# A change to a kernel

A Trainium2 kernel in Tile for eight cores. Each change is traced through the code before it is run; then its result is given, and at the end why.

## The inputs

From the reference program:

~~~python
D_MODEL = 1024
BATCH = 1
SEQ = 1024
DEPTH = 1
CHUNK = 64
HG_HEADS = 8
HG_DK = 64
HG_DV = 64
HG_WIDTH = HG_HEADS * HG_DK
CONV_WIDTH = 512
CONV_K = 3
N_BRANCH = 2
PEER_HEADS = 8
PEER_NKEYS = 128
PEER_N = PEER_NKEYS * PEER_NKEYS
PEER_QDIM = 256
PEER_HALF = PEER_QDIM // 2
PEER_TOPK = 16
PEER_BLOCK = 128
EPS = 1e-6
IN_SPLITS = [HG_WIDTH] * 4 + [CONV_WIDTH] * 3 + [N_BRANCH * D_MODEL]
IN_COLS = sum(IN_SPLITS)
kernel_name = "hybrid_hgrn2_shortconv_peer_block"
_drawn_inputs = setup_float32
def setup_float32(seed: int = 0) -> dict:
    key = jax.random.key(0)
    ks = jax.random.split(key, 18)
    f32 = jnp.float32
    nrm = lambda k, shape, scale: jax.random.normal(k, shape, f32) * scale
    gain = lambda k, shape: 1.0 + 0.02 * jax.random.normal(k, shape, f32)
    return {
        "x": jax.random.normal(ks[0], (BATCH, SEQ, D_MODEL), f32),
        "norm_mix_g": gain(ks[1], (DEPTH, D_MODEL)),
        "w_in": nrm(ks[2], (DEPTH, D_MODEL, IN_COLS), D_MODEL ** -0.5),
        "hg_lb_logits": nrm(ks[3], (DEPTH + 1, HG_WIDTH), 0.1),
        "hg_out_norm_g": gain(ks[4], (DEPTH, HG_WIDTH)),
        "conv_w": nrm(ks[5], (DEPTH, CONV_K, CONV_WIDTH), CONV_K ** -0.5),
        "w_branch_hg": nrm(ks[6], (DEPTH, HG_WIDTH, D_MODEL), HG_WIDTH ** -0.5),
        "w_branch_conv": nrm(ks[7], (DEPTH, CONV_WIDTH, D_MODEL), CONV_WIDTH ** -0.5),
        "w_out": nrm(ks[8], (DEPTH, D_MODEL, D_MODEL), D_MODEL ** -0.5),
        "norm_ffn_g": gain(ks[9], (DEPTH, D_MODEL)),
        "peer_w_query": nrm(ks[10], (DEPTH, D_MODEL, PEER_HEADS * PEER_QDIM), D_MODEL ** -0.5),
        "peer_keys1": nrm(ks[11], (DEPTH, PEER_HEADS, PEER_NKEYS, PEER_HALF), PEER_HALF ** -0.5),
        "peer_keys2": nrm(ks[12], (DEPTH, PEER_HEADS, PEER_NKEYS, PEER_HALF), PEER_HALF ** -0.5),
        "peer_u": nrm(ks[13], (DEPTH, PEER_N, D_MODEL), D_MODEL ** -0.5),
        "peer_v": nrm(ks[14], (DEPTH, PEER_N, D_MODEL), PEER_HEADS ** -0.5),
        "norm_final_g": gain(ks[15], (D_MODEL,)),
    }
def setup_float32(seed=0):
    import zlib
    import numpy as np
    out = dict(_drawn_inputs(seed))
    spreads = {}
    factors = {'hg_lb_logits': 4.449,
     'hg_out_norm_g': 11.979,
     'norm_final_g': 23.435,
     'norm_ffn_g': 10.985}
    for name, (base, spread) in spreads.items():
        noise = np.random.default_rng([zlib.crc32(name.encode()), seed]).standard_normal(out[name].shape)
        drawn = base * np.exp(spread * noise) if base else spread * noise
        out[name] = __import__('jax').numpy.asarray(drawn.astype(out[name].dtype))
    for name, factor in factors.items():
        out[name] = (out[name] * factor).astype(out[name].dtype)
    return out
def setup_inputs():
    return {k: jnp.asarray(v).astype(jnp.bfloat16) for k, v in setup_float32(0).items()}
~~~

## The kernel

This version passes the check below. Parts that the changes do not touch are left out, as marked.

~~~python
import contextlib
import numpy as np
import ml_dtypes
import concourse.bass as bass
from concourse import mybir
from concourse.kernels.custom_comms.mesh import (
    tile_mesh_allgather_device,
    tile_mesh_alltoall_device,
    tile_mesh_reducescatter_device,
)
F32 = mybir.dt.float32
F16 = mybir.dt.float16
BF = mybir.dt.bfloat16
I32 = mybir.dt.int32
AF = mybir.ActivationFunctionType
ALU = mybir.AluOpType
AX = mybir.AxisListType
ALL8 = ("core_a", "core_b", "hbm")
GROUPS = [list(range(8))]
EPS = 1e-6
TG = 16
def input_shard_spec():
    return {
        "x": (None, ALL8, None),
        "peer_u": (None, ALL8, None),
        "peer_v": (None, ALL8, None),
        "conv_w": (None, None, ALL8),
        "hg_lb_logits": (None, ALL8),
        "hg_out_norm_g": (None, ALL8),
    }
def kernel(tc, ins, outs):
# ... lines 32 to 39 left out
    masks = np.concatenate([np.tile(m_cross, (1, 4)), np.tile(m_diag, (1, 4))], axis=1).astype(np.uint16)
# ... lines 41 to 43 left out
    c_iotaE = nc.inline_tensor(np.tile(np.repeat(np.arange(128, dtype=np.float16), TG)[None], (128, 1)), name="c_iotaE")
    c_iota512 = nc.inline_tensor(np.tile(np.arange(128, dtype=np.int32)[None], (128, 4)), name="c_iota4")
    c_iotaA = nc.inline_tensor(np.tile(np.repeat(np.arange(16, dtype=np.float16), 16)[None], (128, 1)), name="c_iotaA")
    na = [16 // (a + 1) for a in range(16)]
    offs = np.concatenate([[0], np.cumsum(na)])
    NCAND = int(offs[-1])
    code = np.concatenate([[a * 16 + b for b in range(na[a])] for a in range(16)]).astype(np.int32)
    c_code = nc.inline_tensor(np.tile(code[None], (128, 8)), name="c_code")
# ... lines 52 to 54 left out
    c_blk = nc.inline_tensor(np.kron(np.eye(32), np.ones((4, 4))).astype(np.float32), name="c_blk")
    c_avg = nc.inline_tensor((np.kron(np.eye(2), np.ones((64, 64))) / 64).astype(ml_dtypes.bfloat16), name="c_avg")
    es = contextlib.ExitStack()
    with es:
        cst = es.enter_context(tc.sbuf_pool(name="cst", bufs=1))
        big = es.enter_context(tc.sbuf_pool(name="big", bufs=1))
        p1 = contextlib.ExitStack()
        w1 = p1.enter_context(tc.sbuf_pool(name="w1", bufs=1))
        hp = contextlib.ExitStack()
        H = hp.enter_context(tc.sbuf_pool(name="hg", bufs=1, side="right"))
        pps = contextlib.ExitStack()
        ps = pps.enter_context(tc.psum_pool(name="ps1", bufs=5))
        ptu_pool = pps.enter_context(tc.psum_pool(name="ptu1", bufs=2))
        pst = pps.enter_context(tc.psum_pool(name="pst1", bufs=1))
        win = ins["w_in"]
        x2 = big.tile([128, 1024], F32, name="x2")
        h2own = big.tile([128, 8, 128], F16, name="h2own")
        kT = big.tile([128, 16, 128], BF, name="kT")
        xo = w1.tile([128, 1024], BF, name="xo")
        nc.sync.dma_start(out=xo[:], in_=ins["x"][0, :, :])
        def load_const(src, shape, dt, pool=cst, eng=None):
            t = pool.tile(shape, dt, name=src.name + "_sb")
            (eng or nc.sync).dma_start(out=t[:], in_=src[:, :])
            return t
        nc.scalar.preload_act_table_set("sigmoid_and_others")
        rows = cst.tile([14, 128], BF, name="rows")
        nc.vector.memset(rows[:], 0.0)
        nc.scalar.dma_start(out=rows[0:8, :], in_=ins["norm_mix_g"][0, :].rearrange("(a p) -> a p", p=128))
        idf = load_const(c_idf, [128, 128], F16, eng=nc.scalar)
        idb = load_const(c_idb, [128, 128], BF)
        nc.sync.dma_start(out=rows[8:10, 0:64], in_=ins["hg_lb_logits"][:, :])
        nc.sync.dma_start(out=rows[10:11, 0:64], in_=ins["hg_out_norm_g"][:, :])
        nc.sync.dma_start(out=rows[11:14, 64:128], in_=ins["conv_w"][0, :, :])
        wc = w1.tile([128, 8, 448], BF, name="wc")
        for j, o in ((0, 512), (1, 3072), (6, 1024), (2, 0), (3, 2560), (4, 1536), (5, 2048)):
            nc.sync.dma_start(
                out=wc[:, :, j * 64:(j + 1) * 64],
                in_=win[0, :, bass.ds(pid * 64 + o, 64)].rearrange("(k p) n -> p k n", p=128),
            )
        mhalf = cst.tile([128, 1], F32, name="mhalf")
        nc.gpsimd.memset(mhalf[:], -0.5)
        def rsqrt(dst, src, eps, rr=slice(0, 128), eng=nc.gpsimd):
            eng.tensor_scalar(dst, src, eps, None, ALU.add)
            nc.gpsimd.tensor_tensor(dst, dst, mhalf[rr, :], ALU.pow)
        cols = cst.tile([128, 14], F32, name="cols")
        ss = cst.tile([128, 1], F32, name="ss")
        junk = w1.tile([128, 1024], BF, name="junk")
        nc.scalar.activation(junk[:], xo[:], AF.Square, scale=1.0 / 32, accum_out=ss[:])
        rsqrt(ss[:], ss[:], EPS)
        xn = w1.tile([128, 1024], F16, name="xn", tag="mg")
        nc.vector.tensor_scalar(xn[:], xo[:], ss[:], None, ALU.mult)
        pt = ptu_pool.tile([128, 16], BF, name="pt_rows", tag="tu")
        nc.tensor.transpose(pt[:, 0:14], rows[:], idb[0:14, 0:14])
        nc.vector.tensor_copy(cols[:], pt[:, 0:14])
        hTs = [big.tile([128, 8, 4, 128], F16, name="hT%d" % a, tag="hT%d" % a) for a in range(2)]
        hTo = w1.tile([128, 8, 128], F16, name="hTo")
        with tc.collective(replica_groups=GROUPS, shared_outs=[t[:] for t in hTs], sems=2) as cc:
            for a in range(2):
                pt = ptu_pool.tile([128, 4, 128], F16, name="pt_x", tag="tu")
                for k in range(4):
                    nc.tensor.transpose(pt[:, k, :], xn[:, (a * 4 + k) * 128:(a * 4 + k + 1) * 128], idf[:])
                hto_inst = nc.vector.tensor_mul(hTo[:, a * 4:a * 4 + 4, :], pt[:], cols[:, a * 4:a * 4 + 4].unsqueeze(2).to_broadcast([128, 4, 128]))
                cc.remote_dma_broadcast_einops(hTs[a][:].rearrange("p r k t -> p r (k t)"), hTo[:, a * 4:a * 4 + 4, :].rearrange("p k t -> p (k t)"),
                                               remote_sem=cc.sems[a], repeat="R p f -> S p R f")
            for a in range(2):
                cc.wait_inc(cc.sems[a], 16, acquire=[hTs[a][:]])
        hTk = lambda k, sl: hTs[k // 4][:, sl, k % 4, :]
        def after(inst, dep):
            tc.add_manual_dep(inst.ins, dep.ins.name, mybir.DependencyInfo(mybir.DependencyClass.Sync, mybir.DependencyReason.DATA),
                              reason="order")
        wg = big.tile([128, 8, 2048], BF, name="wg", tag="UT")
        rst_sb = load_const(c_rst, [128, 512], F32, H)
        avg = load_const(c_avg, [128, 128], BF, H)
        masks_sb = load_const(c_masks, [128, 1024], mybir.dt.uint16, H)
        for k in range(8):
            i_ = nc.sync.dma_start(out=wg[:, k, :], in_=win[0, k * 128:(k + 1) * 128, 3584:5632])
            after(i_, hto_inst)
        wab = w1.tile([128, 8, 1024], BF, name="wab")
        wo = w1.tile([128, 8, 1024], BF, name="wo")
        for q in range(4):
            rs_ = slice(q * 2, q * 2 + 2)
            nc.sync.dma_start(out=wab[0:64, rs_, :], in_=ins["w_branch_hg"][0].rearrange("(r p) n -> p r n", p=64)[:, rs_, :])
            nc.sync.dma_start(out=wab[64:128, rs_, :], in_=ins["w_branch_conv"][0].rearrange("(r p) n -> p r n", p=64)[:, rs_, :])
        for q in range(4):
            rs_ = slice(q * 2, q * 2 + 2)
            nc.sync.dma_start(out=wo[:, rs_, :], in_=ins["w_out"][0].rearrange("(k p) n -> p k n", p=128)[:, rs_, :])
        gff = w1.tile([128, 1024], BF, name="gff")
        gfin = cst.tile([128, 256], BF, name="gfin")
        gfi = ins["norm_final_g"][:]
        nc.sync.dma_start(out=gff[:], in_=ins["norm_ffn_g"][0, :].partition_broadcast(128))
        iota4 = load_const(c_iota512, [128, 512], I32)
        iotaA = load_const(c_iotaA, [128, 256], F16)
        codes = load_const(c_code, [128, 8 * NCAND], I32)
        iotaE = load_const(c_iotaE, [128, 128 * TG], F16)
        nc.sync.dma_start(out=gfin[:], in_=bass.AP(tensor=gfi.tensor, offset=gfi.offset, ap=[[0, 32], [256, 4], [1, 256]]))
        blk = load_const(c_blk, [128, 128], F32)
        lb = cst.tile([128, 4], F32, name="lb")
        nc.vector.tensor_sub(lb[0:64, 0:1], cols[0:64, 8:9], cols[0:64, 9:10])
        nc.scalar.activation(lb[0:64, 1:2], lb[0:64, 0:1], AF.Sigmoid)
        nc.scalar.activation(lb[0:64, 2:3], lb[0:64, 0:1], AF.Sigmoid, scale=-1.0)
        nc.vector.tensor_scalar(lb[0:64, 3:4], lb[0:64, 2:3], -1.0, None, ALU.mult)
        nc.vector.tensor_copy(lb[64:128, :], lb[0:64, :])
        gh = cst.tile([128, 1], F32, name="gh")
        nc.vector.tensor_scalar(gh[0:64, :], cols[0:64, 10:11], 0.5, None, ALU.mult)
        nc.vector.tensor_copy(gh[64:128, :], gh[0:64, :])
        qs = H.tile([128, 512], F32, name="qs")
        sg = H.tile([128, 512], F32, name="sg", tag="T1")
        tq = H.tile([128, 512], F32, name="tq", tag="T2")
        gc = H.tile([64, 1024], F32, name="gc")
        chs = H.tile([128, 1024], F16, name="chs")
        ccs = H.tile([128, 1024], F16, name="ccs")
        u = H.tile([128, 1026], F16, name="u")
        v = H.tile([128, 8, 64], F16, name="v")
        vm = H.tile([128, 8, 4, 64], F16, name="vm")
        PT = H.tile([128, 8, 128], F16, name="PT")
        Y = w1.tile([128, 8, 128], F16, name="Y", tag="Y")
        Yr = w1.tile([128, 8, 128], F16, name="Yr", tag="Yr")
        zer = cst.tile([128, 64], F16, name="zer")
        px = cst.tile([128, 17], F32, name="px")
        dw = cst.tile([128, 3, 64], F16, name="dw")
        nc.gpsimd.memset(u[64:128, 0:2], 0.0)
        nc.gpsimd.memset(vm[:], 0.0)
        nc.gpsimd.memset(PT[:], 0.0)
        epsb = cst.tile([128, 1], F32, name="epsb")
        nc.gpsimd.memset(epsb[:], EPS * 256.0)
        nc.gpsimd.memset(zer[:], 0.0)
        nc.gpsimd.memset(px[:, 0:1], 1.0)
        for j in range(3):
            nc.vector.tensor_scalar(dw[64:128, j, :], idf[64:128, 64:128], cols[64:128, 11 + j:12 + j], None, ALU.mult)
        def proj(c0, n, p=None, ks=range(8)):
            p = p or ps.tile([128, 512], F32, name="p_proj", tag="mm")
            for k in ks:
                nc.tensor.matmul(p[:], wc[:, k, c0:c0 + 128], hTk(k, slice(n * 4, (n + 1) * 4)), start=(k == 0), stop=(k == 7))
            return p
        pf = [proj(0, n, None, range(4)) for n in range(2)]
# ... lines 190 to 192 left out
        lf = H.tile([128, 512], F32, name="lf", tag="T0")
        kk = H.tile([128, 512], F32, name="kk")
        b = H.tile([128, 512], F32, name="b")
# ... lines 196 to 200 left out
        eb = H.tile([128, 512], F32, name="eb")
        d1 = H.tile([128, 512], F32, name="d1", tag="T3")
        d2 = H.tile([128, 512], F32, name="d2", tag="T4")
        d3 = H.tile([128, 512], F32, name="d3", tag="T1")
        e3 = H.tile([128, 512], F32, name="e3", tag="T5")
        qe = H.tile([128, 512], F16, name="qe")
        qf = H.tile([128, 512], F16, name="qf")
        kd = H.tile([128, 512], F16, name="kd")
        q1 = H.tile([128, 512], F16, name="q1")
        k1 = H.tile([128, 512], F16, name="k1")
        q2 = H.tile([128, 512], F32, name="q2", tag="T0")
        k2 = H.tile([128, 512], F32, name="k2", tag="T2")
        pv = ps.tile([128, 512], F32, name="p_v", tag="mm")
# ... lines 214 to 230 left out
        kdT = H.tile([128, 4, 2, 64], F16, name="kdT")
        ptk = pst.tile([128, 4, 128], F16, name="ptk", tag="tp")
# ... lines 233 to 235 left out
        for n in range(2):
            r0 = n * 64
            sl = slice(n * 512, (n + 1) * 512)
            pq = proj(128, n)
            nc.scalar.activation(tq[r0:r0 + 64, :], pq[0:64, :], AF.Tanh, scale=0.5)
            nc.vector.scalar_tensor_tensor(qs[r0:r0 + 64, :], tq[r0:r0 + 64, :], 1.0, pq[0:64, :], ALU.add, ALU.mult)
            nc.scalar.copy(ccs[64:128, sl], pq[64:128, :])
        nc.scalar.activation(eb[:], b[:], AF.Exp)
        nc.vector.tensor_mul(q2[:], qs[:], e3[:])
        nc.vector.tensor_mul(k2[:], kk[:], d3[:])
        dec = H.tile([128, 32, 16], F32, name="dec")
        ebl = eb[:].rearrange("p (c t) -> p c t", t=32)[:, :, 31]
        d2v = d2[:].rearrange("p (c t) -> p c t", t=32)
        bm = b32[:, :, 15:16].to_broadcast([128, 16, 16])
        nc.gpsimd.tensor_sub(d2v[:, :, 0:16], bm, b32[:, :, 0:16])
        nc.gpsimd.tensor_sub(d2v[:, :, 16:32], b32[:, :, 16:32], bm)
        nc.scalar.activation(d2[:], d2[:], AF.Exp)
        nc.gpsimd.tensor_copy(dec[:], ebl.unsqueeze(1).to_broadcast([128, 32, 16]))
        nc.gpsimd.memset(dec[:, :, 0:1], 0.0)
        nc.gpsimd.tensor_mul(k1[:], kk[:], d2[:])
        nc.gpsimd.tensor_mul(q1[:], qs[:], d2[:])
        S16 = H.tile([128, 64, 16], F16, name="S16")
        for eh in range(2):
            pu = ps.tile([128, 32, 16], F32, name="p_u", tag="mm")
            for h in range(2):
                for j in range(4):
                    nc.tensor.matmul(pu[h * 64:h * 64 + 64, :, 4 * j:4 * j + 4].rearrange("p e c -> p c e"), kdT[:, j, h, :],
                                     vm[:, h * 4 + j, :, eh * 32:(eh + 1) * 32], start=True, stop=True)
            nc.vector.tensor_tensor_scan(S16[:, eh * 32:(eh + 1) * 32, :].rearrange("p e c -> p (e c)"), dec[:].rearrange("p e c -> p (e c)"),
                                         pu[:].rearrange("p e c -> p (e c)"), 0.0, ALU.mult, ALU.add)
        nc.vector.tensor_mul(qe[:], qs[:], eb[:])
        nc.vector.tensor_tensor_scan(px[:, 1:17], ebl, zer[:, 0:16], 1.0, ALU.mult, ALU.add)
        nc.vector.tensor_mul(qf[64:128, :].rearrange("p (c t) -> p c t", t=32), qe[64:128, :].rearrange("p (c t) -> p c t", t=32),
                             px[64:128, 0:16].unsqueeze(2).to_broadcast([64, 16, 32]))
        Se = H.tile([128, 64], F16, name="Se")
        nc.vector.tensor_copy(Se[64:128, :], S16[0:64, :, 15])
        osq = H.tile([128, 512], BF, name="osq", tag="T4")
        mo = H.tile([128, 512], F32, name="mo", tag="T3")
        ro = H.tile([128, 512], F32, name="ro", tag="T5")
        pos = []
        for h in range(2):
            hb = h * 64
            pa = ps.tile([128, 512], F32, name="p_s1", tag="mm")
            pb = ps.tile([128, 512], F32, name="p_s2", tag="mm")
            for j in range(4):
                sl = slice(j * 128, (j + 1) * 128)
                nc.tensor.matmul(pb[:, sl], k2[hb:hb + 64, sl], q2[hb:hb + 64, sl], start=True, stop=True)
            for j in range(4):
                sl = slice(j * 128, (j + 1) * 128)
                nc.tensor.matmul(pa[:, sl], k1[hb:hb + 64, sl], q1[hb:hb + 64, sl], start=True, stop=True)
            PTh = PT[:, h * 4:(h + 1) * 4, :].rearrange("p a b -> p (a b)")
            nc.vector.copy_predicated(PTh, masks_sb[:, 512:1024], pb[:])
            nc.vector.copy_predicated(PTh, masks_sb[:, 0:512], pa[:])
            po = ps.tile([128, 512], F32, name="p_o", tag="mm")
            pos.append(po)
            oh = po[hb:hb + 64, :]
            nc.tensor.matmul(oh, Se[64:128, :] if h else zer[0:64, :], qf[64:128, :] if h else qe[0:64, :], start=True, stop=False, skip_group_check=True)
            for c in range(1, 16):
                cl = slice(c * 32, (c + 1) * 32)
                nc.tensor.matmul(oh[:, cl], S16[hb:hb + 64, :, c - 1], qe[hb:hb + 64, cl], start=False, stop=False, skip_group_check=True)
            for j in range(4):
                nc.tensor.matmul(oh[:, j * 128:(j + 1) * 128], v[:, h * 4 + j, :], PT[:, h * 4 + j, :], start=False, stop=True, skip_group_check=True)
        pgs = []
        for n in range(2):
            sl = slice(n * 512, (n + 1) * 512)
            pg = proj(256, n)
            pgs.append(pg)
            nc.scalar.activation(gc[:, sl], pg[0:64, :], AF.Tanh, scale=0.5)
            nc.vector.scalar_tensor_tensor(gc[:, sl], gc[:, sl], 1.0, pg[0:64, :], ALU.add, ALU.mult)
        for h in range(2):
            hb = h * 64
            hs = slice(hb, hb + 64)
            sl = slice(h * 512, (h + 1) * 512)
            nc.scalar.activation(osq[hs, :], pos[h][hs, :], AF.Square)
            nc.vector.scalar_tensor_tensor(mo[hs, :], pos[h][hs, :], gh[hs, :], gc[:, sl], ALU.mult, ALU.mult)
        pss = ps.tile([128, 512], F32, name="p_ss", tag="mm")
        nc.tensor.matmul(pss[:], avg[:], osq[:], start=True, stop=True)
        with tc.manual_schedule(engines={mybir.EngineType.Activation}):
            nc.scalar.preload_act_table_set("natural_log_exp_and_others")
            nc.scalar.activation(ro[:], pss[:], AF.Ln, bias=epsb[:])
            nc.scalar.activation(ro[:], ro[:], AF.Exp, scale=-0.5)
        for h in range(2):
            hs = slice(h * 64, h * 64 + 64)
            nc.vector.tensor_mul(Y[0:64, h * 4:(h + 1) * 4, :].rearrange("p a b -> p (a b)"), mo[hs, :], ro[hs, :])
        gts = w1.tile([128, 2048], F16, name="gts")
        for g in range(4):
            p = ps.tile([128, 512], F32, name="p_g", tag="mm")
            for k in range(8):
                nc.tensor.matmul(p[:], hTo[:, k, :], wg[:, k, g * 512:(g + 1) * 512], start=(k == 0), stop=(k == 7))
            nc.scalar.activation(gts[:, g * 512:(g + 1) * 512], p[:], AF.Tanh, scale=0.5)
        for n in range(2):
            sl = slice(n * 512, (n + 1) * 512)
            nc.gpsimd.tensor_mul(u[64:128, 2 + n * 512:2 + (n + 1) * 512], chs[64:128, sl], ccs[64:128, sl])
            pc_ = ps.tile([128, 512], F32, name="p_cv", tag="mm")
            for d in range(3):
                nc.tensor.matmul(pc_[64:128, :], dw[64:128, d, :], u[64:128, d + n * 512:d + (n + 1) * 512], start=(d == 0), stop=(d == 2))
            cv = H.tile([128, 512], F32, name="cv", bufs=2)
            nc.scalar.copy(cv[64:128, :], pc_[64:128, :])
            nc.vector.tensor_mul(Y[64:128, n * 4:(n + 1) * 4, :].rearrange("p a b -> p (a b)"), cv[64:128, :], pgs[n][64:128, :])
        tile_mesh_alltoall_device(tc, Yr[:], Y[:], replica_groups=GROUPS)
        hp.close()
        mg = w1.tile([128, 1024], F16, name="mg", tag="mg")
        mgT = w1.tile([128, 8, 128], F16, name="mgT", tag="Y")
        for n in range(2):
            sl = slice(n * 512, (n + 1) * 512)
            pa = ps.tile([128, 512], F32, name="p_ma", tag="mm")
            pb = ps.tile([128, 512], F32, name="p_mb", tag="mm")
            for r in range(8):
                ma_inst = nc.tensor.matmul(pa[:], Yr[0:64, r, :], wab[0:64, r, sl], start=(r == 0), stop=(r == 7))
                nc.tensor.matmul(pb[:], Yr[64:128, r, :], wab[64:128, r, sl], start=(r == 0), stop=(r == 7))
            t1 = w1.tile([128, 512], F32, name="m1", bufs=2)
            t2 = w1.tile([128, 512], F32, name="m2", bufs=2)
            nc.vector.scalar_tensor_tensor(t1[:], gts[:, n * 512:(n + 1) * 512], 1.0, pa[:], ALU.add, ALU.mult)
            nc.vector.scalar_tensor_tensor(t2[:], gts[:, 1024 + n * 512:1024 + (n + 1) * 512], 1.0, pb[:], ALU.add, ALU.mult)
            nc.vector.tensor_add(mg[:, sl], t1[:], t2[:])
            ptm = pst.tile([128, 4, 128], F16, name="ptm", tag="tp")
            for k in range(4):
                nc.tensor.transpose(ptm[:, k, :], mg[:, n * 512 + k * 128:n * 512 + (k + 1) * 128], idf[:])
            nc.scalar.copy(mgT[:, n * 4:(n + 1) * 4, :], ptm[:])
        xss = cst.tile([128, 2], F32, name="xss")
        pxs = [ps.tile([128, 512], F32, name="p_x%d" % n, tag="mm") for n in range(2)]
        for a in range(2):
            for n in range(2):
                for k in range(a * 4, a * 4 + 4):
                    nc.tensor.matmul(pxs[n][:], mgT[:, k, :], wo[:, k, n * 512:(n + 1) * 512], start=(k == 0), stop=(k == 7))
        for n in range(2):
            sl = slice(n * 512, (n + 1) * 512)
            nc.vector.scalar_tensor_tensor(x2[:, sl], pxs[n][:], 0.5, xo[:, sl], ALU.mult, ALU.add)
            nc.scalar.activation(junk[:, sl], x2[:, sl], AF.Square, scale=1.0 / 32, accum_out=xss[:, n:n + 1])
        nc.vector.tensor_add(xss[:, 0:1], xss[:, 0:1], xss[:, 1:2])
        rsqrt(xss[:, 0:1], xss[:, 0:1], EPS)
        h2 = w1.tile([128, 1024], F16, name="h2", tag="Yr")
        h2Ts = [big.tile([128, 8, 4, 128], F16, name="h2T%d" % a, tag="hT%d" % a) for a in range(2)]
        with tc.collective(replica_groups=GROUPS, shared_outs=[t[:] for t in h2Ts], sems=2) as cc:
            for n in range(2):
                sl = slice(n * 512, (n + 1) * 512)
                nc.vector.scalar_tensor_tensor(h2[:, sl], x2[:, sl], xss[:, 0:1], gff[:, sl], ALU.mult, ALU.mult)
                pth = pst.tile([128, 4, 128], F16, name="pth", tag="tp")
                for k in range(4):
                    nc.tensor.transpose(pth[:, k, :], h2[:, n * 512 + k * 128:n * 512 + (k + 1) * 128], idf[:])
                nc.scalar.copy(h2own[:, n * 4:(n + 1) * 4, :], pth[:])
                cc.remote_dma_broadcast_einops(h2Ts[n][:].rearrange("p r k t -> p r (k t)"), h2own[:, n * 4:(n + 1) * 4, :].rearrange("p k t -> p (k t)"),
                                               remote_sem=cc.sems[n], repeat="R p f -> S p R f")
            for n in range(2):
                cc.wait_inc(cc.sems[n], 16, acquire=[h2Ts[n][:]])
        UT = big.tile([128, 8, 2048], BF, name="UT", tag="UT")
        for g in range(2):
            kst = w1.tile([128, 8, 128], BF, name="kst", tag="us", bufs=4)
            nc.sync.dma_start(out=kst[:], in_=ins["peer_keys%d" % (g + 1)][0].rearrange("h n c -> n h c"))
            ptk2 = ptu_pool.tile([128, 8, 128], BF, name="ptk2", tag="tu")
            for k in range(8):
                nc.tensor.transpose(ptk2[:, k, :], kst[:, k, :], idb[:])
            nc.scalar.copy(kT[:, g * 8:(g + 1) * 8, :], ptk2[:])
        for i in range(16):
            us = w1.tile([128, 1024], BF, name="us", tag="us", bufs=4)
            nc.sync.dma_start(out=us[:], in_=ins["peer_u"][0, i * 128:(i + 1) * 128, :])
            ptu = ptu_pool.tile([128, 8, 128], BF, name="ptu", tag="tu")
            for k in range(8):
                nc.tensor.transpose(ptu[:, k, :], us[:, k * 128:(k + 1) * 128], idb[:])
            (nc.vector.tensor_copy if i % 3 == 0 else nc.scalar.copy)(UT[:, :, i * 128:(i + 1) * 128], ptu[:])
        wqs = es.enter_context(tc.sbuf_pool(name="wqs", bufs=1, side="right", reuse_waits="tile"))
        WV = wqs.tile([128, 8, 2048], BF, name="WV", tag="WV")
        for g in range(4):
            for a in range(2):
                i_ = nc.sync.dma_start(out=WV[:, a * 4:a * 4 + 4, g * 512:(g + 1) * 512],
                                       in_=ins["peer_w_query"][0].rearrange("(k p) n -> p k n", p=128)[:, a * 4:a * 4 + 4, g * 512:(g + 1) * 512])
                after(i_, ma_inst)
        p1.close()
        pps.close()
        w2 = es.enter_context(tc.sbuf_pool(name="w2", bufs=1, reuse_waits="tile"))
        ps2 = es.enter_context(tc.psum_pool(name="ps2", bufs=5, reuse_waits="tile"))
        act = w2.tile([128, 16, 8, 128], F16, name="act")
        qT = w2.tile([128, 16, 128], F16, name="qT", tag="qT")
        sp = w2.tile([128, 2048], I32, name="sp", tag="Gs", bufs=2)
        v12 = w2.tile([128, 16, 16], F32, name="v12")
        with tc.high_priority(offset=260):
            for g in range(4):
                p = ps2.tile([128, 512], F32, name="p_q", tag="u")
                for j in range(4):
                    m = g * 4 + j
                    for k in range(8):
                        nc.tensor.matmul(p[:, j * 128:(j + 1) * 128], WV[:, k, m * 128:(m + 1) * 128], h2own[:, k, :], start=(k == 0), stop=(k == 7))
                nc.scalar.copy(qT[:, g * 4:(g + 1) * 4, :], p[:].rearrange("p (a b) -> p a b", b=128))
                p = ps2.tile([128, 512], F32, name="p_s", tag="u")
                for j in range(4):
                    m = g * 4 + j
                    nc.tensor.matmul(p[:, j * 128:(j + 1) * 128], qT[:, m, :], kT[:, (m % 2) * 8 + m // 2, :], start=True, stop=True)
                nc.vector.scalar_tensor_tensor(sp[:, g * 512:(g + 1) * 512], p[:].bitcast(I32), -128, iota4[:], ALU.bitwise_and, ALU.bitwise_or)
            spf = sp[:].bitcast(F32)
            for m in range(16):
                sm = spf[:, m * 128:(m + 1) * 128]
                rep = w2.tile([128, 128], F32, name="rep", bufs=3)
# ... lines 428 to 430 left out
        V = wqs.tile([128, 16, 1024], BF, name="V", tag="WV")
        for q in range(8):
            nc.sync.dma_start(out=V[:, q * 2:q * 2 + 2, :], in_=ins["peer_v"][0].rearrange("(i p) d -> p i d", p=128)[:, q * 2:q * 2 + 2, :])
        i12 = w2.tile([128, 256], I32, name="i12")
        nc.vector.tensor_scalar(i12[:], v12[:].rearrange("p a b -> p (a b)").bitcast(I32), 127, None, ALU.bitwise_and)
        i12f = w2.tile([128, 16, 16], F16, name="i12f")
        nc.vector.tensor_copy(i12f[:].rearrange("p a b -> p (a b)"), i12[:])
        iE = w2.tile([128, 16, 16, 16], F16, name="iE", tag="OO", bufs=2)
        nc.scalar.copy(iE[:], i12f[:].unsqueeze(3).to_broadcast([128, 16, 16, 16]))
        vv = v12[:].rearrange("p (h s) k -> p h s k", s=2)
        cand = w2.tile([128, 8, NCAND], F32, name="cand")
# ... lines 442 to 447 left out
        ts = w2.tile([128, 8, 16], F32, name="ts")
        for h in range(8):
            rep2 = w2.tile([128, NCAND], F32, name="rep2", bufs=3)
# ... lines 451 to 453 left out
        ci = w2.tile([128, 8, 2, 16], I32, name="ci")
# ... lines 455 to 457 left out
        cf = w2.tile([128, 16, 16], F16, name="cf")
        nc.vector.tensor_copy(cf[:].rearrange("p a k -> p (a k)"), ci[:].rearrange("p h s k -> p (h s k)"))
        eq = w2.tile([128, 16, 16, 16], F16, name="eq", tag="OO", bufs=2)
# ... lines 461 to 464 left out
        ge = w2.tile([128, 8, 16], F32, name="ge")
# ... lines 466 to 469 left out
        trio = w2.tile([128, 3, 128], F16, name="trio")
# ... lines 471 to 473 left out
        gz = cst.tile([128, 8], F32, name="gz")
# ... lines 475 to 477 left out
        ptr = ps2.tile([128, 3, 128], F16, name="ptr", tag="g", bufs=3)
        for s in range(3):
            nc.tensor.transpose(ptr[:, s, :], trio[:, s, :], idf[:])
        trT = w2.tile([128, 3, 128], F16, name="trT")
# ... lines 482 to 484 left out
        for pc in range(4):
            Gs = w2.tile([128, 128, 32], F16, name="Gs", tag="Gs", bufs=2)
            for tg in range(32 // TG):
                OO = w2.tile([128, 2, 128, TG], F16, name="OO", tag="OO", bufs=2)
# ... lines 489 to 494 left out
                for t4 in range(TG // 4):
                    p = ps2.tile([128, 512], F32, name="p_G", tag="g", bufs=3)
# ... lines 497 to 500 left out
            Gr = w2.tile([128, 8, 16, 32], F16, name="Gr", bufs=3)
# ... lines 502 to 504 left out
        for q in range(2):
            for i in range(16):
                p = ps2.tile([128, 512], F32, name="p_u2", tag="u")
# ... lines 508 to 512 left out
        x2r = w2.tile([128, 4, 256], F32, name="x2r", tag="qT")
        for g in range(4):
            nc.sync.dma_start(out=x2r[:, g, :], in_=x2[g * 32:(g + 1) * 32, :].rearrange("p (c e) -> p c e", c=4))
        fr = w2.tile([128, 4, 256], BF, name="fr")
        fin = x2r
        fa = big.tile([128, 4, 8, 256], BF, name="fa", tag="UT")
        fss = cst.tile([128, 4], F32, name="fss")
        out_v = out[0].rearrange("t d -> (t d)").rearrange("(r q e) -> q r e", r=8, e=256)
        def finals(Rg, g, r0, r1):
            rr = slice(r0, r1)
            pr = ps2.tile([128, 256], F32, name="p_r", tag="g", bufs=3)
# ... lines 524 to 527 left out
            pm = ps2.tile([128, 1], F32, name="p_m", tag="g", bufs=3)
# ... lines 529 to 534 left out
        for vt in range(8):
# ... lines 536 to 539 left out
            Pp = w2.tile([128, 4, 256], BF, name="Pp", tag="Gs", bufs=2)
            pp = [ps2.tile([128, 512], F32, name="p_v%d" % d, tag="u") for d in range(2)]
# ... lines 542 to 547 left out
            if v2 == 0:
                Rg = w2.tile([128, 8, 256], BF, name="Rg", tag="OO", bufs=2)
# ... lines 550 to 562 left out
~~~

## The check

Each version is built for the chip and then run in the instruction-level simulator with its race detector on. The run must end, and the outputs must be finite and agree with the reference within bounds. A version can fail by a data race, a semaphore race, a deadlock, NaN or inf, wrong values, a read of memory that it has not written, or a refusal by the build. The simulator fills memory that was never written with NaN and refuses most reads of bytes that still belong to an earlier tile. Tile gives a tile its slot at its first write; tiles of one tag take their slots in the order in which the code first writes them, while other ready work may be reordered; a deadlock over slots is found when the kernel is built.

## Change 1, to the kernel above

~~~diff
--- before.py
+++ after.py
@@ -122,32 +122,27 @@
         def after(inst, dep):
             tc.add_manual_dep(inst.ins, dep.ins.name, mybir.DependencyInfo(mybir.DependencyClass.Sync, mybir.DependencyReason.DATA),
                               reason="order")
-        wg = big.tile([128, 8, 2048], BF, name="wg", tag="UT")
         rst_sb = load_const(c_rst, [128, 512], F32, H)
         avg = load_const(c_avg, [128, 128], BF, H)
         masks_sb = load_const(c_masks, [128, 1024], mybir.dt.uint16, H)
-        for k in range(8):
-            i_ = nc.sync.dma_start(out=wg[:, k, :], in_=win[0, k * 128:(k + 1) * 128, 3584:5632])
-            after(i_, hto_inst)
         wab = w1.tile([128, 8, 1024], BF, name="wab")
         wo = w1.tile([128, 8, 1024], BF, name="wo")
+        wgs = []
+        def load_gate(g):
+            wg = w1.tile([128, 8, 512], BF, name="wg", bufs=2)
+            for a in range(2):
+                i_ = nc.sync.dma_start(out=wg[:, a * 4:a * 4 + 4, :],
+                                       in_=win[0, :, 3584 + g * 512:4096 + g * 512].rearrange("(k p) n -> p k n", p=128)[:, a * 4:a * 4 + 4, :])
+                after(i_, hto_inst)
+            wgs.append(wg)
+        load_gate(0)
+        load_gate(1)
         for q in range(4):
             rs_ = slice(q * 2, q * 2 + 2)
-            nc.sync.dma_start(out=wab[0:64, rs_, :], in_=ins["w_branch_hg"][0].rearrange("(r p) n -> p r n", p=64)[:, rs_, :])
-            nc.sync.dma_start(out=wab[64:128, rs_, :], in_=ins["w_branch_conv"][0].rearrange("(r p) n -> p r n", p=64)[:, rs_, :])
-        for q in range(4):
-            rs_ = slice(q * 2, q * 2 + 2)
-            nc.sync.dma_start(out=wo[:, rs_, :], in_=ins["w_out"][0].rearrange("(k p) n -> p k n", p=128)[:, rs_, :])
-        gff = w1.tile([128, 1024], BF, name="gff")
-        gfin = cst.tile([128, 256], BF, name="gfin")
-        gfi = ins["norm_final_g"][:]
-        nc.sync.dma_start(out=gff[:], in_=ins["norm_ffn_g"][0, :].partition_broadcast(128))
-        iota4 = load_const(c_iota512, [128, 512], I32)
-        iotaA = load_const(c_iotaA, [128, 256], F16)
-        codes = load_const(c_code, [128, 8 * NCAND], I32)
-        iotaE = load_const(c_iotaE, [128, 128 * TG], F16)
-        nc.sync.dma_start(out=gfin[:], in_=bass.AP(tensor=gfi.tensor, offset=gfi.offset, ap=[[0, 32], [256, 4], [1, 256]]))
-        blk = load_const(c_blk, [128, 128], F32)
+            i_ = nc.sync.dma_start(out=wab[0:64, rs_, :], in_=ins["w_branch_hg"][0].rearrange("(r p) n -> p r n", p=64)[:, rs_, :])
+            after(i_, hto_inst)
+            i_ = nc.sync.dma_start(out=wab[64:128, rs_, :], in_=ins["w_branch_conv"][0].rearrange("(r p) n -> p r n", p=64)[:, rs_, :])
+            after(i_, hto_inst)
         lb = cst.tile([128, 4], F32, name="lb")
         nc.vector.tensor_sub(lb[0:64, 0:1], cols[0:64, 8:9], cols[0:64, 9:10])
         nc.scalar.activation(lb[0:64, 1:2], lb[0:64, 0:1], AF.Sigmoid)
@@ -272,20 +267,22 @@
         osq = H.tile([128, 512], BF, name="osq", tag="T4")
         mo = H.tile([128, 512], F32, name="mo", tag="T3")
         ro = H.tile([128, 512], F32, name="ro", tag="T5")
-        pos = []
         for h in range(2):
             hb = h * 64
-            pa = ps.tile([128, 512], F32, name="p_s1", tag="mm")
             pb = ps.tile([128, 512], F32, name="p_s2", tag="mm")
             for j in range(4):
                 sl = slice(j * 128, (j + 1) * 128)
                 nc.tensor.matmul(pb[:, sl], k2[hb:hb + 64, sl], q2[hb:hb + 64, sl], start=True, stop=True)
+            pa = ps.tile([128, 512], F32, name="p_s1", tag="mm")
             for j in range(4):
                 sl = slice(j * 128, (j + 1) * 128)
                 nc.tensor.matmul(pa[:, sl], k1[hb:hb + 64, sl], q1[hb:hb + 64, sl], start=True, stop=True)
             PTh = PT[:, h * 4:(h + 1) * 4, :].rearrange("p a b -> p (a b)")
             nc.vector.copy_predicated(PTh, masks_sb[:, 512:1024], pb[:])
             nc.vector.copy_predicated(PTh, masks_sb[:, 0:512], pa[:])
+        pos = []
+        for h in range(2):
+            hb = h * 64
             po = ps.tile([128, 512], F32, name="p_o", tag="mm")
             pos.append(po)
             oh = po[hb:hb + 64, :]
@@ -295,19 +292,10 @@
                 nc.tensor.matmul(oh[:, cl], S16[hb:hb + 64, :, c - 1], qe[hb:hb + 64, cl], start=False, stop=False, skip_group_check=True)
             for j in range(4):
                 nc.tensor.matmul(oh[:, j * 128:(j + 1) * 128], v[:, h * 4 + j, :], PT[:, h * 4 + j, :], start=False, stop=True, skip_group_check=True)
-        pgs = []
-        for n in range(2):
-            sl = slice(n * 512, (n + 1) * 512)
-            pg = proj(256, n)
-            pgs.append(pg)
-            nc.scalar.activation(gc[:, sl], pg[0:64, :], AF.Tanh, scale=0.5)
-            nc.vector.scalar_tensor_tensor(gc[:, sl], gc[:, sl], 1.0, pg[0:64, :], ALU.add, ALU.mult)
         for h in range(2):
-            hb = h * 64
-            hs = slice(hb, hb + 64)
-            sl = slice(h * 512, (h + 1) * 512)
+            hs = slice(h * 64, h * 64 + 64)
             nc.scalar.activation(osq[hs, :], pos[h][hs, :], AF.Square)
-            nc.vector.scalar_tensor_tensor(mo[hs, :], pos[h][hs, :], gh[hs, :], gc[:, sl], ALU.mult, ALU.mult)
+            nc.vector.scalar_tensor_tensor(mo[hs, :], pos[h][hs, :], gh[hs, :], gc[:, h * 512:(h + 1) * 512], ALU.mult, ALU.mult)
         pss = ps.tile([128, 512], F32, name="p_ss", tag="mm")
         nc.tensor.matmul(pss[:], avg[:], osq[:], start=True, stop=True)
         with tc.manual_schedule(engines={mybir.EngineType.Activation}):
@@ -317,40 +305,53 @@
         for h in range(2):
             hs = slice(h * 64, h * 64 + 64)
             nc.vector.tensor_mul(Y[0:64, h * 4:(h + 1) * 4, :].rearrange("p a b -> p (a b)"), mo[hs, :], ro[hs, :])
+        cbs = H.tile([128, 1024], F16, name="cbs")
+        for n in range(2):
+            sl = slice(n * 512, (n + 1) * 512)
+            pg = proj(256, n, ptu_pool.tile([128, 512], F32, name="p_pg", tag="tu"))
+            nc.scalar.activation(gc[:, sl], pg[0:64, :], AF.Tanh, scale=0.5)
+            nc.vector.scalar_tensor_tensor(gc[:, sl], gc[:, sl], 1.0, pg[0:64, :], ALU.add, ALU.mult)
+            nc.scalar.copy(cbs[64:128, sl], pg[64:128, :])
         gts = w1.tile([128, 2048], F16, name="gts")
         for g in range(4):
-            p = ps.tile([128, 512], F32, name="p_g", tag="mm")
+            p = ptu_pool.tile([128, 512], F32, name="p_g", tag="tu")
             for k in range(8):
-                nc.tensor.matmul(p[:], hTo[:, k, :], wg[:, k, g * 512:(g + 1) * 512], start=(k == 0), stop=(k == 7))
+                nc.tensor.matmul(p[:], hTo[:, k, :], wgs[g][:, k, :], start=(k == 0), stop=(k == 7))
             nc.scalar.activation(gts[:, g * 512:(g + 1) * 512], p[:], AF.Tanh, scale=0.5)
+            if g < 2:
+                load_gate(g + 2)
         for n in range(2):
             sl = slice(n * 512, (n + 1) * 512)
             nc.gpsimd.tensor_mul(u[64:128, 2 + n * 512:2 + (n + 1) * 512], chs[64:128, sl], ccs[64:128, sl])
-            pc_ = ps.tile([128, 512], F32, name="p_cv", tag="mm")
+            pc_ = ptu_pool.tile([128, 512], F32, name="p_cv", tag="tu")
             for d in range(3):
                 nc.tensor.matmul(pc_[64:128, :], dw[64:128, d, :], u[64:128, d + n * 512:d + (n + 1) * 512], start=(d == 0), stop=(d == 2))
-            cv = H.tile([128, 512], F32, name="cv", bufs=2)
-            nc.scalar.copy(cv[64:128, :], pc_[64:128, :])
-            nc.vector.tensor_mul(Y[64:128, n * 4:(n + 1) * 4, :].rearrange("p a b -> p (a b)"), cv[64:128, :], pgs[n][64:128, :])
+            nc.vector.tensor_mul(Y[64:128, n * 4:(n + 1) * 4, :].rearrange("p a b -> p (a b)"), pc_[64:128, :], cbs[64:128, sl])
+        for q in range(4):
+            rs_ = slice(q * 2, q * 2 + 2)
+            nc.sync.dma_start(out=wo[:, rs_, :], in_=ins["w_out"][0].rearrange("(k p) n -> p k n", p=128)[:, rs_, :])
+        gff = w1.tile([128, 1024], BF, name="gff")
+        nc.sync.dma_start(out=gff[:], in_=ins["norm_ffn_g"][0, :].partition_broadcast(128))
         tile_mesh_alltoall_device(tc, Yr[:], Y[:], replica_groups=GROUPS)
         hp.close()
-        mg = w1.tile([128, 1024], F16, name="mg", tag="mg")
+        ma_first = None
         mgT = w1.tile([128, 8, 128], F16, name="mgT", tag="Y")
         for n in range(2):
             sl = slice(n * 512, (n + 1) * 512)
             pa = ps.tile([128, 512], F32, name="p_ma", tag="mm")
             pb = ps.tile([128, 512], F32, name="p_mb", tag="mm")
             for r in range(8):
-                ma_inst = nc.tensor.matmul(pa[:], Yr[0:64, r, :], wab[0:64, r, sl], start=(r == 0), stop=(r == 7))
+                mi_ = nc.tensor.matmul(pa[:], Yr[0:64, r, :], wab[0:64, r, sl], start=(r == 0), stop=(r == 7))
+                ma_first = ma_first or mi_
                 nc.tensor.matmul(pb[:], Yr[64:128, r, :], wab[64:128, r, sl], start=(r == 0), stop=(r == 7))
-            t1 = w1.tile([128, 512], F32, name="m1", bufs=2)
-            t2 = w1.tile([128, 512], F32, name="m2", bufs=2)
+            t1 = w1.tile([128, 512], F16, name="m1", bufs=2)
+            t2 = w1.tile([128, 512], F16, name="m2", bufs=2)
             nc.vector.scalar_tensor_tensor(t1[:], gts[:, n * 512:(n + 1) * 512], 1.0, pa[:], ALU.add, ALU.mult)
             nc.vector.scalar_tensor_tensor(t2[:], gts[:, 1024 + n * 512:1024 + (n + 1) * 512], 1.0, pb[:], ALU.add, ALU.mult)
-            nc.vector.tensor_add(mg[:, sl], t1[:], t2[:])
-            ptm = pst.tile([128, 4, 128], F16, name="ptm", tag="tp")
+            ptm = pst.tile([128, 4, 128], F32, name="ptm", tag="tp")
             for k in range(4):
-                nc.tensor.transpose(ptm[:, k, :], mg[:, n * 512 + k * 128:n * 512 + (k + 1) * 128], idf[:])
+                nc.tensor.matmul(ptm[:, k, :], t1[:, k * 128:(k + 1) * 128], idf[:], start=True, stop=False)
+                nc.tensor.matmul(ptm[:, k, :], t2[:, k * 128:(k + 1) * 128], idf[:], start=False, stop=True)
             nc.scalar.copy(mgT[:, n * 4:(n + 1) * 4, :], ptm[:])
         xss = cst.tile([128, 2], F32, name="xss")
         pxs = [ps.tile([128, 512], F32, name="p_x%d" % n, tag="mm") for n in range(2)]
@@ -362,8 +363,8 @@
             sl = slice(n * 512, (n + 1) * 512)
             nc.vector.scalar_tensor_tensor(x2[:, sl], pxs[n][:], 0.5, xo[:, sl], ALU.mult, ALU.add)
             nc.scalar.activation(junk[:, sl], x2[:, sl], AF.Square, scale=1.0 / 32, accum_out=xss[:, n:n + 1])
-        nc.vector.tensor_add(xss[:, 0:1], xss[:, 0:1], xss[:, 1:2])
-        rsqrt(xss[:, 0:1], xss[:, 0:1], EPS)
+        nc.vector.scalar_tensor_tensor(xss[:, 0:1], xss[:, 0:1], EPS, xss[:, 1:2], ALU.add, ALU.add)
+        nc.gpsimd.tensor_tensor(xss[:, 0:1], xss[:, 0:1], mhalf[:], ALU.pow)
         h2 = w1.tile([128, 1024], F16, name="h2", tag="Yr")
         h2Ts = [big.tile([128, 8, 4, 128], F16, name="h2T%d" % a, tag="hT%d" % a) for a in range(2)]
         with tc.collective(replica_groups=GROUPS, shared_outs=[t[:] for t in h2Ts], sems=2) as cc:
@@ -389,17 +390,26 @@
         for i in range(16):
             us = w1.tile([128, 1024], BF, name="us", tag="us", bufs=4)
             nc.sync.dma_start(out=us[:], in_=ins["peer_u"][0, i * 128:(i + 1) * 128, :])
-            ptu = ptu_pool.tile([128, 8, 128], BF, name="ptu", tag="tu")
-            for k in range(8):
-                nc.tensor.transpose(ptu[:, k, :], us[:, k * 128:(k + 1) * 128], idb[:])
+            with tc.issue_after(ma_first.ins) if i >= 8 else contextlib.nullcontext():
+                ptu = ptu_pool.tile([128, 8, 128], BF, name="ptu", tag="tu")
+                for k in range(8):
+                    nc.tensor.transpose(ptu[:, k, :], us[:, k * 128:(k + 1) * 128], idb[:])
             (nc.vector.tensor_copy if i % 3 == 0 else nc.scalar.copy)(UT[:, :, i * 128:(i + 1) * 128], ptu[:])
+        gfin = cst.tile([128, 256], BF, name="gfin")
+        gfi = ins["norm_final_g"][:]
+        iota4 = load_const(c_iota512, [128, 512], I32)
+        iotaA = load_const(c_iotaA, [128, 256], F16)
+        codes = load_const(c_code, [128, 8 * NCAND], I32)
+        iotaE = load_const(c_iotaE, [128, 128 * TG], F16)
+        nc.sync.dma_start(out=gfin[:], in_=bass.AP(tensor=gfi.tensor, offset=gfi.offset, ap=[[0, 32], [256, 4], [1, 256]]))
+        blk = load_const(c_blk, [128, 128], F32)
         wqs = es.enter_context(tc.sbuf_pool(name="wqs", bufs=1, side="right", reuse_waits="tile"))
         WV = wqs.tile([128, 8, 2048], BF, name="WV", tag="WV")
         for g in range(4):
             for a in range(2):
                 i_ = nc.sync.dma_start(out=WV[:, a * 4:a * 4 + 4, g * 512:(g + 1) * 512],
                                        in_=ins["peer_w_query"][0].rearrange("(k p) n -> p k n", p=128)[:, a * 4:a * 4 + 4, g * 512:(g + 1) * 512])
-                after(i_, ma_inst)
+                after(i_, ma_first)
         p1.close()
         pps.close()
         w2 = es.enter_context(tc.sbuf_pool(name="w2", bufs=1, reuse_waits="tile"))
~~~

### Trace

1. Hunks in order.
 - Gate weights: `wg` leaves big/"UT" and becomes w1 tiles of [128,8,512], bufs=2, filled by `load_gate`. `wab` loads gain `after(hto_inst)`. The `wo`, `gff` and constant loads leave this place.
 - Attention: `pb` is made before `pa`, and the `po` work moves to a second h loop. The `pgs` block (proj 256, both `gc` writes) leaves its place before the `osq`/`mo` loop.
 - Later: new `cbs`; a `proj(256, n, ...)` loop on tag "tu" writes `gc` and `cbs`, standing after the `Y[0:64]` multiplies. `p_g` and `p_cv` go to "tu". `cv` goes. `wo` and `gff` load here.
 - Merge: `mg` goes; `t1`,`t2` become F16; `ptm` becomes F32 and is filled by pairs of matmuls.
 - Norm: `EPS` is folded into one scalar_tensor_tensor, then pow.
 - PEER: `issue_after(ma_first.ins)` for i >= 8; constants load here; WV waits for `ma_first`.

2. Gate slots. `load_gate(0)` and `load_gate(1)` fill two slots of 8192 bytes. At g=0 the matmuls read `wgs[0]`, then `load_gate(2)` appends a third tile to `wgs`. Does it overwrite slot 0 too early? Its first write takes a slot released after the eight g=0 matmuls, which are traced before it. At g=1 `load_gate(3)` follows likewise; g=2 and g=3 read `wgs[2]` and `wgs[3]`, already appended. Columns: 3584+512g to 4096+512g, so g=3 ends at 5632, as before. The added `after` edges point to an earlier instruction. No cycle.

3. SBUF space, since w1 grows.
 - w1: xo 2048, wc 7168, junk 2048, tag mg 2048, hTo 2048, Y 2048, Yr 2048, wab 16384, wo 16384, gff 2048, gts 4096, m1 2048, m2 2048, us 8192, wg 16384 = 87040.
 - big: 4096 + 2048 + 4096 + 16384 + 32768 = 59392.
 - cst, with small tiles rounded to 32 bytes: about 10976 (NCAND is 50, so `codes` is 1600).
 - hg, printed tiles: rst 2048, avg 256, masks 2048, qs 2048, T0 to T5 12288, gc 4096, chs/ccs 4096, u 2080, v 1024, vm 4096, PT 2048, kk/b 4096, eb 2048, five F16 tiles 5120, kdT 1024, dec 2048, S16 2048, Se 128, cbs 2048 = 54688.
 - Sum 212096. The Trainium skill's SBUF page gives about 208 KiB usable on trn2, 212992 bytes. The printed tiles fit by less than 900 bytes. Left-out lines might hold another H tile; that is not guessed at. Space remains tight, without a shown overflow.

4. PSUM slots. Pools hold 5 + 2 + 1 = 8 banks. In the score loops each h writes `pb`, then `pa`, both released by copy_predicated; two `po` and one `pss` follow on five slots. On "tu": p_pg twice, p_g four times, p_cv twice, each one 2 KiB bank, each read by ScalarE or VectorE instructions traced right after its matmuls. No tile needs a third slot held to release its own. That closes for slots.

5. Who writes `gc` before its readers? The tile is `gc = H.tile([64, 1024], F32, name="gc")`, without a tag of its own that another printed tile shares. Its printed writers before the change:
 `nc.scalar.activation(gc[:, sl], pg[0:64, :], AF.Tanh, scale=0.5)` and the in-place scalar_tensor_tensor, n=0 on columns 0:512, n=1 on 512:1024. They stood before the `mo` loop.
 After the change the order of the text is:
 - h loop: `osq`, then `nc.vector.scalar_tensor_tensor(mo[hs, :], pos[h][hs, :], gh[hs, :], gc[:, h * 512:(h + 1) * 512], ALU.mult, ALU.mult)`.
 - `pss`, the Ln/Exp pair, and the multiply of `mo` and `ro` into `Y[0:64]`.
 - Only then `cbs` and the n loop with the two `gc` writes.

6. First trip, h=0: `mo[0:64]` reads `gc[0:64, 0:512]`. Last trip, h=1: `mo[64:128]` reads columns 512:1024. Neither range has a writer traced earlier among the printed lines. Could scheduling bring the Tanh forward? Dependencies follow the order of tracing, so the pair read-then-write is a write-after-read: the later `gc` write must wait for the `mo` read. No reorder gives the value to the reader. Could the left-out lines write `gc`? Lines 190-192, 196-200, 214-230 and 233-235 stand before; a write there of the gate is not shown, and the gate comes from wc columns 256:320 through `proj(256, n)`, whose only printed call is the late one. No line closes the question. `gc` gets its slot only at its first write, which comes later, so the read meets bytes that belong to nothing written under that name.

7. What would follow if the read went on: unwritten bytes are NaN, so `mo`, `Y[0:64]` and every core's `Yr` would carry it through `pa`. The refused or unwritten read comes earlier.

8. `cbs`. Tracing order: `nc.scalar.copy(cbs[64:128, sl], pg[64:128, :])` precedes the multiply `pc_[64:128, :]`, `cbs[64:128, sl]`. The multiply takes one PSUM input and one SBUF input, legal for VectorE under the PSUM page's limit of one PSUM tensor input.

9. `ptm`. For k=0 the first matmul has start=True, the second start=False onto the same 128 columns; k=1 then starts again in the same bank. The PSUM page states that a start clears bits over the whole bank but not data, and k=0's group is already finished, so its sum stays. Four 128-column F32 blocks are 2048 bytes, exactly one bank. t1.T @ identity plus t2.T @ identity is the transposed sum. This holds.

10. Norm fold: `xss0 + EPS + xss1`, then pow with `mhalf` on GpSimd, SBUF only: same value as before. `gff` is loaded before its read at `h2`. `iota4`, `iotaA`, `codes`, `iotaE`, `gfin` and `blk` load ahead of the printed `iota4` use in `sp`; the other uses are in left-out lines that come later still (partly left out: finals).

11. PE order: `issue_after(ma_first.ins)` names the n=0, r=0 matmul, traced before the i=8 transposes, so the edge points back. WV waits for `ma_first`, which needs `Yr` from the all-to-all; the hg space it takes was closed before, and `wqs` has reuse_waits. No cycle is seen.

12. Weighing. The gate ring, banks, `cbs`, `ptm` and the edges close; space is narrow but fits on printed tiles. The `gc` read in step 6 precedes its only printed writes on every schedule and is met at the first `mo` instruction. The forecast is a read of memory never written. A build refusal over the slotless tile, or NaN named first, is the lesser alternative.

Verdict before the run: it reads memory that it has not written, or goes out of bounds (chance of passing: 4 in 100).

### Result

The version read memory that it had not written, or went out of bounds.

~~~text
concourse.bass_interp.WorkerFailure: Worker process crashed during simulation: 1 (exit code 1), 2 (exit code 1), 3 (exit code 1), 4 (exit code 1), 5 (exit code 1), 6 (exit code 1), 7 (exit code 1), 8 (exit code 1)
Worker 1 raised RuntimeError: Attempt to read data for sbuf tensor gc_215 (id: 34) accessed memory that's uninitialized
(The other workers' errors are in this exception's `raised`, and on stderr.)
~~~

## Trying a fix

Steps 5 and 6 found it: `gc_215` (id: 34), named by worker 1, is the tile `gc`, read by the `mo` multiply before its gate loop. The gate values must exist first, so that loop moves whole, with `cbs`, before the `osq`/`mo` loop, keeping tag "tu".

~~~diff
--- before.py
+++ after.py
@@ -293,4 +293,11 @@
             for j in range(4):
                 nc.tensor.matmul(oh[:, j * 128:(j + 1) * 128], v[:, h * 4 + j, :], PT[:, h * 4 + j, :], start=False, stop=True, skip_group_check=True)
+        cbs = H.tile([128, 1024], F16, name="cbs")
+        for n in range(2):
+            sl = slice(n * 512, (n + 1) * 512)
+            pg = proj(256, n, ptu_pool.tile([128, 512], F32, name="p_pg", tag="tu"))
+            nc.scalar.activation(gc[:, sl], pg[0:64, :], AF.Tanh, scale=0.5)
+            nc.vector.scalar_tensor_tensor(gc[:, sl], gc[:, sl], 1.0, pg[0:64, :], ALU.add, ALU.mult)
+            nc.scalar.copy(cbs[64:128, sl], pg[64:128, :])
         for h in range(2):
             hs = slice(h * 64, h * 64 + 64)
@@ -306,11 +313,4 @@
             hs = slice(h * 64, h * 64 + 64)
             nc.vector.tensor_mul(Y[0:64, h * 4:(h + 1) * 4, :].rearrange("p a b -> p (a b)"), mo[hs, :], ro[hs, :])
-        cbs = H.tile([128, 1024], F16, name="cbs")
-        for n in range(2):
-            sl = slice(n * 512, (n + 1) * 512)
-            pg = proj(256, n, ptu_pool.tile([128, 512], F32, name="p_pg", tag="tu"))
-            nc.scalar.activation(gc[:, sl], pg[0:64, :], AF.Tanh, scale=0.5)
-            nc.vector.scalar_tensor_tensor(gc[:, sl], gc[:, sl], 1.0, pg[0:64, :], ALU.add, ALU.mult)
-            nc.scalar.copy(cbs[64:128, sl], pg[64:128, :])
         gts = w1.tile([128, 2048], F16, name="gts")
         for g in range(4):
~~~

Both column halves of `gc` are now written before `mo` reads them, and `cbs` still precedes its only read. No tile is added, so the space total stays. The two `p_pg` tiles keep their places in tag "tu", ahead of `p_g`, and each is released by its own readers. The main risk is a fault in the later merge or PEER stages, which the stopped run never reached. Chance of passing: 80 in 100.

The patched version passed the check.

The run confirms that both halves of `gc` now have a writer before `mo` reads them, and that the rest of the change passes beside it; no hunk was tested alone, and the patched version was not run on a chip. The patch cures the fault. It gives up the late place of the gate loop; moving the `osq`/`mo` loop, `pss`, the Ln/Exp pair and the `Y[0:64]` multiplies behind that loop would by the code also supply the order.

## Why change 1 failed

Tile derives its dependencies from the order of the text. A write traced after a read must wait for that read, so no schedule can feed the reader from it. Before the change the `pgs` loop stood ahead of the `mo` loop, and that place alone protected the lines.

A chip would be harmed as well: by the code, `mo` would multiply by whatever bytes lay there, and `Y` would carry the wrong product into the all-to-all. Not run.

The trace in hindsight. The forecast was right. Step 6 decided it, and step 5 had the order of the text that it rests on.

Step 4 holds for the "tu" tiles; `po` of h=0, which is read only in a later h loop, is on "mm", where the five slots suffice. Step 3's sums recount as given; its margin of less than 900 bytes leaves out any H tile in unprinted lines, as the step itself says. Step 10's "same value" holds only up to rounding, since `EPS` is now added before `xss[:, 1:2]`.

The patched version keeps the same tiles, `cbs` included, so its build settles the doubt over space. The `ptm` matmul pairs and the `issue_after` edges also stand in it, and the check passed with them.

To carry over. When a change moves a producer loop or its consumer, check that each tile the consumer reads has a writer earlier in the text, since Tile orders a later write behind the read instead of feeding it.
